# A change to a kernel

A Trainium2 kernel in Tile. Each change is traced through the code before it is run; then its result is given, and at the end why.

## The inputs

From the reference program:

~~~python
D_MODEL = 1024
BATCH = 1
SEQ = 256
DEPTH = 1
CHUNK = 64
Q_BLOCK = 128
MLA_HEADS = 8
Q_LORA = 384
KV_LORA = 256
NOPE_DIM = 64
ROPE_DIM = 32
V_DIM = 64
ROPE_THETA = 10000.0
POOL_WIDTH = 512
POOL_WINDOWS = (2, 4, 8, 16)
N_POOL_GROUPS = len(POOL_WINDOWS)
POOL_GROUP_DIM = POOL_WIDTH // N_POOL_GROUPS
MEM_LEN = 256
MEM_HEADS = 4
MEM_HEAD_DIM = D_MODEL // MEM_HEADS
N_GROUPS = 4
EXPERTS_PER_GROUP = 8
N_EXPERTS = N_GROUPS * EXPERTS_PER_GROUP
EXPERT_FF = 256
TOP_K = 2
EPS = 1e-6
IN_SPLITS = tuple(int(v) for v in np.cumsum([Q_LORA, KV_LORA, ROPE_DIM, POOL_WIDTH, D_MODEL]))
IN_COLS = Q_LORA + KV_LORA + ROPE_DIM + POOL_WIDTH + 2 * D_MODEL
DEPTH_2 = 2
GRID_W = 64
HEAD_DIM = 64
A_Q_HEADS = 8
A_KV_HEADS = 2
A_GROUP = A_Q_HEADS // A_KV_HEADS
B_HEADS = 4
B_V_DIM = 2 * HEAD_DIM
A_WIDTH = A_Q_HEADS * HEAD_DIM
B_WIDTH = B_HEADS * B_V_DIM
A_Q_COLS = A_Q_HEADS * HEAD_DIM
A_KV_COLS = A_KV_HEADS * HEAD_DIM
B_QK_COLS = 2 * B_HEADS * HEAD_DIM
N_BRANCH = 2
def setup_inputs(seed=0):
    out = dict(first_inputs(seed))
    for name, value in second_inputs(seed + 1).items():
        if name != "x":
            out[name + "_2"] = value
    return out
def setup_inputs(seed=0):
    import zlib
    import numpy as np
    out = dict(_drawn_inputs(seed))
    spreads = {}
    factors = {'mix_norm_g': 4.214,
     'q_norm_g': 8.0,
     'kv_norm_g': 7.362,
     'xattn_norm_g': 8.0,
     'mem_norm_g': 7.152,
     'b_router_group': 8.0,
     'b_router_expert': 4.045,
     'final_norm_g': 3.037,
     'ada_b_2': 4.83,
     'norm_g_2': 7.346,
     'qk_g_2': 8.0,
     'lam_p_2': 3.19,
     'subln_g_2': 38.707,
     'b_gate_2': 51.074,
     'final_g_2': 8.304}
    for name, (base, spread) in spreads.items():
        noise = np.random.default_rng([zlib.crc32(name.encode()), seed]).standard_normal(out[name].shape)
        drawn = base * np.exp(spread * noise) if base else spread * noise
        out[name] = __import__('jax').numpy.asarray(drawn.astype(out[name].dtype))
    for name, factor in factors.items():
        out[name] = (out[name] * factor).astype(out[name].dtype)
    return out
~~~

## The kernel

This version passes the check below. Parts that the changes do not touch are left out, as marked.

~~~python
import math
from contextlib import ExitStack
import numpy as np
import concourse.bass as bass
import concourse.tile as tile
from concourse import mybir
from concourse.bass import ds
F32 = mybir.dt.float32
F32R = mybir.dt.float32r
I32 = mybir.dt.int32
AF = mybir.ActivationFunctionType
ALU = mybir.AluOpType
AX = mybir.AxisListType
PSUM = bass.MemoryType.PSUM
P = 128
D = 1024
S = 256
NT = 2
KD = D // P
# ... lines 20 to 25 left out
CAP = 32
# ... lines 27 to 39 left out
def _constants():
# ... lines 41 to 45 left out
    iota = np.broadcast_to(np.arange(CAP, dtype=np.float32), (P, CAP))
    down = np.broadcast_to(np.arange(8, 0, -1, dtype=np.float32), (P, 8))
    blk = np.zeros((P, NGRP, 32), np.float32)
    for j in range(NGRP):
        blk[p, j, EPG * j + p // CAP] = 1.0
    c["moe"] = np.concatenate([tri, iota, blk.reshape(P, -1), down], axis=1)
# ... lines 52 to 72 left out
    row = np.repeat(np.arange(rows), 64) - rows // 2
    col = np.tile(np.arange(64), rows) - 32
    ang = np.stack([row, col], axis=1).astype(np.float32)[:, :, None] * inv[None, None, :]
# ... lines 76 to 98 left out
_ROWS = [
# ... lines 100 to 104 left out
    ("final_norm_g", 1024, lambda i: i["final_norm_g"]),
    ("ffn_norm_g", 1024, lambda i: i["ffn_norm_g"]),
    ("final_g", 1024, lambda i: i["final_g_2"]),
    ("b_router", 36, lambda i: np.concatenate([i["b_router_group"].reshape(-1), i["b_router_expert"].reshape(-1)])),
# ... lines 109 to 128 left out
class Stream:
# ... lines 130 to 134 left out
        self.live = {"raw": 0, "hi": 0, "lo": 0}
# ... lines 136 to 142 left out
        p.raw = K.wpool.tile([P, PIECE], F32, name="w", tag=tag, bufs=self.cap[tag])
# ... lines 144 to 148 left out
        p.hi = K.wpool.tile([P, PIECE], F32R, name="whi", tag="hi", bufs=N_HI)
# ... lines 150 to 153 left out
        p.lo = K.wpool.tile([P, PIECE], F32R, name="wlo", tag="lo", bufs=N_HI)
        K.nc.vector.tensor_sub(p.lo[:, : p.n], p.raw[:, : p.n], p.hi[:, : p.n].bitcast(F32))
        self.live[p.tag] -= 1
        p.raw = None
# ... lines 158 to 160 left out
        order, live, cap = self.order, self.live, self.cap
# ... lines 162 to 214 left out
            self.pos += 1
        p = self.order[self.pos]
        assert p.key == key, (p.key, key)
        self.pump(self.pos)
        self._run_deferred()
        assert (p.raw if p.kind == "R" else p.lo) is not None
        self.pos += 1
        return p
    def done(self, *ps):
        for p in ps:
            if p.kind == "S":
                self.live["hi"] -= 1
                self.live["lo"] -= 1
            else:
                self.live[p.tag] -= 1
            p.raw = p.hi = p.lo = None
        self.pump()
    def _ada(self, p):
        _, l, m, i = p.key
        self.K.ada_piece(l, m, i, p.raw)
        self.live[p.tag] -= 1
        p.raw = None
        if i == KD - 1:
            self.deferred.append((self.clock + 2, (l, m), lambda: self.K.ada_finish(l, m)))
    def ada_need(self, l, m):
        if (l, m) not in self.ada_done:
            if self.rec:
                self.order.append(Piece(("need", l, m), "N", 0, None))
                for i in range(KD):
                    p = Piece(("ada", l, m, i), "A", PIECE, None)
                    self._load(p, "raw")
                    self._ada(p)
            else:
                at = next((i for i, p in enumerate(self.order) if p.key == ("ada", l, m, KD - 1)))
                if self.i_lo <= at:
                    self.pump(at)
            self._run_deferred((l, m))
        return self.ada_done[(l, m)]
def _ada_src(l, m, i):
    return lambda inp: inp["ada_w_2"][l][i * P:(i + 1) * P, m * D:(m + 1) * D]
def plan(order):
    seq = [p for p in order if p.kind != "N"]
    need = {}
    n = 0
    for p in order:
        if p.kind == "N":
            need[p.key[1:]] = n
        else:
            n += 1
    first = next(i for i, p in enumerate(seq) if p.key[0] == "ffn")
    moe = next(i for i, p in enumerate(seq) if p.kind == "R")
    vecs = sorted(need)
    at = []
    early = vecs[:ADA_EARLY]
    k = 0
    tot = KD * len(early)
    for l, m in early:
        for i in range(KD):
            at.append((8 + (moe - 16 - 8) * (k + 1) / tot, (l, m, i)))
            k += 1
    late = vecs[ADA_EARLY:]
    end = need[vecs[-1]] - 24
    tot = KD * len(late)
    k = 0
    for l, m in late:
        for i in range(KD):
            at.append((first + 12 + (end - first - 12) * (k + 1) / tot, (l, m, i)))
            k += 1
    cap = len(seq)
    for i in reversed(range(len(at))):
        l, m, q = at[i][1]
        cap = min(cap, need[(l, m)] - 8 - (KD - 1 - q), at[i][0])
        at[i] = (cap, at[i][1])
    out = []
    j = 0
    for i, p in enumerate(seq):
        while j < len(at) and at[j][0] <= i:
            l, m, q = at[j][1]
            out.append(Piece(("ada", l, m, q), "A", PIECE, _ada_src(l, m, q)))
            j += 1
# ... lines 295 to 301 stand in the diff
        self.ctx = ctx
        e = ctx.enter_context
        self.cpool = e(tc.tile_pool(name="cpool", bufs=1))
        self.wpool = e(tc.tile_pool(name="wpool", bufs=1))
        self.psum = e(tc.tile_pool(name="psum", bufs=1, space=PSUM))
        self._tags = {}
        self.S = Stream(self, order)
        self.noff = 0
        self.order_off = {}
        self._filler, self._filled = [], 0
        self._later = []
    def piece_ap(self, p):
        if self.S.rec:
            return self.a["w"][0: P * p.n].rearrange("(p n) -> p n", p=P)
        if p.kind == "R":
            return self.a["wm"][p.off][:, : p.n]
        return self.a["w"][p.off: p.off + P * p.n].rearrange("(p n) -> p n", p=P)
    def ct(self, shape, dt=F32, name="c", tag=None, bufs=1):
        return self.cpool.tile(shape, dt, name=name, tag=tag or name, bufs=bufs)
    def ps(self, tag, name="ps"):
        bufs = {"acc": 4, "mm": 2, "tr": 2}[tag]
        return self.psum.tile([P, 512], F32, name=name, tag=tag, bufs=bufs)
    def row(self, dst, name, off=0, n=None):
        n = ROW_W[name] if n is None else n
        r = self.a["rows"]
        self.nc.scalar.dma_start(dst, bass.AP(tensor=r.tensor, offset=r.offset + ROW_OFF[name] + off,
                                              ap=[[0, P], [1, n]]))
    def gcol(self, name, i=0, n=1):
        o = COL_OFF[name] + i
        return self.cols[:, o: o + n]
    def mm3(self, out, xh, xl, wh, wl, start, stop):
        mm = self.nc.tensor.matmul
        mm(out, lhsT=xh, rhs=wh, start=start, stop=False)
        mm(out, lhsT=xh, rhs=wl, start=False, stop=False)
        mm(out, lhsT=xl, rhs=wh, start=False, stop=stop)
    def tr(self, out, in_):
        k = in_.shape[0]
        self.nc.tensor.transpose(out, in_, self.ident[:k, :k])
    def rsqrt(self, y, v, t, scale, n=1):
        V = self.nc.vector
        b2 = -((scale / 2) ** (1 / 3))
        b1 = (-b2 / 2) ** (1 / 3)
        b0 = -((b1 / 2) ** (1 / 3))
        magic = 1.5 * 2 ** 23 * (127 - 0.0450466) + 2 ** 23 * math.log2(-b0) - 2 ** 31
        V.tensor_scalar(y.bitcast(I32), v.bitcast(I32), -0.5, float(np.float32(magic)), op0=ALU.mult, op1=ALU.add)
        for b in (b0, b1, b2):
            if n == 1:
                V.scalar_tensor_tensor(t, y, v, y, op0=ALU.mult, op1=ALU.mult)
            else:
                V.tensor_tensor(t, y, y, op=ALU.mult)
                V.tensor_tensor(t, t, v, op=ALU.mult)
            V.scalar_tensor_tensor(y, t, -3.0 * b * b, y, op0=ALU.add, op1=ALU.mult)
    def small(self, n=1, name="sm"):
        return self.cpool.tile([P, 16], F32, name=name, tag="small", bufs=24)[:, :n]
    def ss(self, dst, src, scale=1.0):
        junk = self.ct([P, 512], mybir.dt.bfloat16, name="junk")
        self.nc.scalar.activation(junk[:, : src.shape[1]], src, AF.Square, scale=scale, accum_out=dst)
    def stat(self):
        return self.cpool.tile([P, 16], F32, name="stat", tag="small", bufs=24)
    def rstd(self, st, width, two=True):
        V = self.nc.vector
        if two:
            V.tensor_scalar(st[:, 2:3], st[:, 0:1], st[:, 1:2], EPS * width, op0=ALU.add, op1=ALU.add)
        else:
            V.tensor_scalar(st[:, 2:3], st[:, 0:1], EPS * width, None, op0=ALU.add)
        self.rsqrt(st[:, 3:4], st[:, 2:3], st[:, 4:5], math.sqrt(width))
        return st[:, 3:4]
    def split_T(self, hi, lo, src, gain=None):
        A, V = self.nc.scalar, self.nc.vector
        if gain is None:
            A.activation(hi, src, AF.Copy)
            V.tensor_sub(lo, src, hi.bitcast(F32))
        else:
            A.activation(hi, src, AF.Identity, scale=gain)
            V.scalar_tensor_tensor(lo, src, gain, hi.bitcast(F32), op0=ALU.mult, op1=ALU.subtract)
    def transpose_split(self, hi, lo, src, kts, t, k0=0):
        for b in range(0, kts, 4):
            n = min(4, kts - b)
            o = self.ps("tr")
            for k in range(n):
# ... lines 382 to 400 left out
    def dense(self, name, hi, lo, kt, width, src, evac, cb=512, tag="acc", outer=None, mid=None, pre=None, post=None):
# ... lines 402 to 456 left out
    def ada_piece(self, l, m, i, raw):
        V = self.nc.vector
        if i == 0:
            self.ada_acc = self.ct([P, D], name="adaacc", bufs=2)
# ... lines 461 to 467 left out
    def ada_finish(self, l, m):
        nc = self.nc
        acc = self.ada_accs.pop((l, m))
        if m % 3 == 2:
            r = self.ct([P, D], name="growt", tag="grow", bufs=3)
            self.row(r, "ada_b", (l * 9 + m) * D, D)
            for h in range(2):
                o = self.ps("tr")
                nc.tensor.matmul(o, lhsT=self.ones, rhs=acc[:, h * 512:(h + 1) * 512], start=True, stop=True)
                nc.vector.tensor_add(r[:, h * 512:(h + 1) * 512], r[:, h * 512:(h + 1) * 512], o)
        else:
            r = self.ct([P, KD], name="acolt", tag="acol", bufs=6)
            o = self.ps("tr")
            for k in range(KD):
                nc.tensor.matmul(o[:, k: k + 1], lhsT=acc[:, k * P:(k + 1) * P], rhs=self.ones[:, 0:1],
                                 start=True, stop=True)
            nc.vector.tensor_add(r, o[:, :KD], self.gcol("ada_b", (l * 9 + m) * 8, 8))
# ... lines 485 to 489 left out
        return self.cpool.tile([P, D], dt, name=name, tag="xs", bufs=2)
    def gain_row(self, name):
        r = self.ct([P, D], name="growt", tag="grow", bufs=3)
        self.row(r, name)
        return r
    def build(self):
        nc = self.nc
        a = self.a
        A = nc.scalar
        self.h = [self.ct([P, D], name=f"h{t}") for t in range(NT)]
        self.cst = self.ct([P, 256], name="cst")
        self.ident, self.ones = self.cst[:, 0:128], self.cst[:, 128:256]
        self.cols = self.ct([P, NCOL], name="cols")
        self.xh = self.ct([P, KD, S], F32R, name="xh")
        self.xl = self.ct([P, KD, S], F32R, name="xl")
        self.ada_accs = {}
        self.c_act = self.ct([P, 8], name="c_act")
        nc.sync.dma_start(self.h[0], a["x"][0:P, :])
        n1 = NormGain(self, "mix_norm_g")
# ... lines 509 to 520 left out
        for f in (self.mixer, self.cross, self.moe, self.block2):
# ... lines 522 to 530 left out
    def mixer(self, nrm):
        nc, a = self.nc, self.a
        A, V, T = nc.scalar, nc.vector, nc.tensor
        nxt = None
        with self.phase("mix1") as pool:
# ... lines 536 to 541 left out
            self.row(kvrow, "kv_norm_g")
            self.row(qrow, "q_norm_g")
            pos = self.ct([P, 2], I32, name="pos")
            invf = self.ct([P, 16], name="invf")
            A.dma_start(pos, a["pos"])
            A.dma_start(invf, a["invf"])
            cs = self.ct([P, 2, 2, 16], name="cs")
            rs = nrm.rs
            def tables():
                posf = self.small(2)
                V.tensor_copy(posf, pos)
                ang = self.ct([P, 2, 16], name="ang")
                for t in range(NT):
                    V.tensor_scalar(ang[:, t], invf, posf[:, t: t + 1], None, op0=ALU.mult)
                kk = self.ct([P, 2, 16], name="kk")
# ... lines 557 to 594 left out
            self.run(self.dense("w_kv", self.xh, self.xl, 8, 288, lambda i: w_in(i)[:, 384:672], kvz_ev, cb=288,
                                mid=lambda: nrm.post(1)))
# ... lines 597 to 619 left out
            for t in range(NT):
                kr = kvz[:, t, 256:288].unsqueeze(1)
                o = self.ct([P, 2, 1, 16], name="ro", bufs=2)
# ... lines 623 to 682 left out
                        o = self.ps("tr")
# ... lines 684 to 714 left out
                    o = self.ps("tr")
# ... lines 716 to 725 left out
                ov = self.ps("tr")
# ... lines 727 to 753 left out
            yT = lambda t: self.transpose_split(self.xh, self.xl, ga[t], KD, t)
            self.run(self.dense("w_ab", OT[0], OT[1], 4, 1024, lambda i: i["w_attn_branch"][0], ab_ev, outer=2, post=yT))
            nxt = NormGain(self, "xattn_norm_g")
            self.run(self.dense("w_mo", self.xh, self.xl, 8, 1024, lambda i: i["w_mix_out"][0], self.res_ev(0.5),
                                mid=lambda: yT(1), pre=nxt.pre, post=nxt.post))
            self.flush()
        return nxt
# ... lines 761 to 765 left out
    def cross(self, nrm):
        nc, a = self.nc, self.a
        A, V, T = nc.scalar, nc.vector, nc.tensor
        with self.phase("cross") as pool:
# ... lines 770 to 772 left out
                return pool.tile(shape, F32, name=name, tag="pt", bufs=5)
            mem = s8([P, 2, D], name="mem")
            for t in range(NT):
                A.dma_start(mem[:, t], a["mem"][t * P:(t + 1) * P, :])
            mrow = self.gain_row("mem_norm_g")
            mT = [s8([P, KD, S], F32R, name="mT") for _ in range(2)]
            mrs = [None, None]
            rs = nrm.rs
            mkT = s8([P, KD, S], name="mkT")
            mv = s8([P, 2, D], name="mv")
            def mem_T(t):
                st = self.stat()
                for b in range(2):
                    self.ss(st[:, b:b + 1], mem[:, t, b * 512:(b + 1) * 512])
                V.tensor_tensor(mem[:, t], mem[:, t], mrow, op=ALU.mult)
                mrs[t] = self.rstd(st, D)
                self.defer(1, lambda: self.transpose_split(mT[0], mT[1], mem[:, t], KD, t))
            def to_T(dst, src, t, b):
                o = self.ps("tr")
                for k in range(4):
                    self.tr(o[:, k * P:(k + 1) * P], src[:, k * P:(k + 1) * P])
                V.tensor_copy(dst[:, 4 * b:4 * b + 4, t * P:(t + 1) * P], o.rearrange("p (k c) -> p k c", k=4))
            def T_ev(dst, r, blk):
                def f(t, b, o):
                    k = pt([P, 512], "zT")
                    A.activation(k, o, AF.Identity, scale=r[t])
                    self.defer(2, lambda: to_T(dst, k, t, blk))
                return f
            def v_ev(blk):
                def f(t, b, o):
                    A.activation(mv[:, t, blk * 512:(blk + 1) * 512], o, AF.Identity, scale=mrs[t])
                return f
            qT = s8([P, KD, S], name="qT")
            def proj(b):
                sl = slice(b * 512, (b + 1) * 512)
                sv = slice(D + b * 512, D + (b + 1) * 512)
                return [
                    self.dense(f"w_xq{b}", self.xh, self.xl, 8, 512, lambda i: i["w_xq"][0][:, sl], T_ev(qT, rs, b),
                               mid=(lambda: nrm.post(1)) if b == 0 else None),
                    self.dense(f"w_xk{b}", mT[0], mT[1], 8, 512, lambda i: i["w_xkv"][0][:, sl], T_ev(mkT, mrs, b)),
                    self.dense(f"w_xv{b}", mT[0], mT[1], 8, 512, lambda i: i["w_xkv"][0][:, sv], v_ev(b)),
                ]
            p0 = proj(0)
            self.defer(2, lambda: mem_T(0))
            self.defer(3, lambda: mem_T(1))
            for g in p0:
                self.run(g)
            self._filler = proj(1)
            SC = 1.0 / math.sqrt(256.0)
            OO = s8([P, 2, 4, S], name="OO")
            def scores(hp, t):
                sc = self.ps("mm")
                for u in range(2):
                    for k in range(2):
                        c = 4 * hp + 2 * u + k
                        T.matmul(sc[:, u * S:(u + 1) * S], lhsT=qT[:, c, t * P:(t + 1) * P], rhs=mkT[:, c, :],
                                 start=(k == 0), stop=(k == 1))
                mx = self.small(4, "mx")
                V.tensor_reduce(mx[:, 0:2], sc.rearrange("p (u c) -> p u c", u=2), axis=AX.X, op=ALU.max)
                V.tensor_scalar(mx[:, 0:2], mx[:, 0:2], -SC, None, op0=ALU.mult)
                p = pt([P, 2, S], "p")
                for u in range(2):
                    A.activation(p[:, u], sc[:, u * S:(u + 1) * S], AF.Exp, bias=mx[:, u:u + 1], scale=SC,
                                 accum_out=mx[:, 2 + u:3 + u])
                rc = self.small(2, "rc")
                V.reciprocal(rc, mx[:, 2:4])
                return p, rc
            def values(hp, t, p, rc):
                o = self.ps("tr")
                for u in range(2):
                    for k in range(2):
                        self.tr(o[:, (2 * u + k) * P:(2 * u + k + 1) * P], p[:, u, k * P:(k + 1) * P])
                pT = pt([P, 2, 2, P], "pT")
                V.tensor_copy(pT, o.rearrange("p (u k c) -> p u k c", u=2, k=2))
                self.fill(1)
                ov = self.ps("tr")
                for u in range(2):
                    hd = 2 * hp + u
                    for k in range(2):
                        T.matmul(ov[:, u * S:(u + 1) * S], lhsT=pT[:, u, k], rhs=mv[:, k, hd * S:(hd + 1) * S],
# ... lines 853 to 858 stand in the diff
                self.fill(2)
                values(0, t, *p)
                self.fill(1)
            self.fill_all()
            self.flush()
            wo = {}
            def xo_get(q, b):
                wo[q, b] = self.S.get(("w_xo", q, b), "S", PIECE,
                                      lambda i: _kp(i["w_xo"][0][q * 256:(q + 1) * 256, b * 512:(b + 1) * 512]))
            def part(t, b, kh, o):
                for q in (2 * kh, 2 * kh + 1):
                    if t == 0:
                        xo_get(q, b)
                    p = wo[q, b]
                    for k in range(2):
                        kt = 2 * q + k
                        sk = (slice(None), kt, slice(t * P, (t + 1) * P))
                        sl = slice(k * 512, (k + 1) * 512)
                        self.mm3(o, self.xh[sk], self.xl[sk], p.hi[:, sl], p.lo[:, sl], kt == 0, kt == KD - 1)
                    if t == 1:
                        self.S.done(p)
            def oT(hp, t):
                o = self.ps("tr")
                src = OO[:, t].rearrange("p h c -> p (h c)")
                for k in range(4):
# ... lines 884 to 890 stand in the diff
            for b in range(2):
                part(0, b, 0, acc[b])
            values(1, 0, *p)
            p = scores(1, 1)
            oT(1, 0)
            oT(0, 1)
            for b in range(2):
                part(0, b, 1, acc[b])
                self.res_ev(1.0)(0, b, acc[b])
                nxt.pre(0, b)
            values(1, 1, *p)
            oT(1, 1)
        def tail():
            for b in range(2):
                o = self.ps("acc", "xo")
                for kh in range(2):
                    part(1, b, kh, o)
                    yield
                self.res_ev(1.0)(1, b, o)
                nxt.pre(1, b)
        nxt.tail = tail()
        return nxt
    def moe(self, nrm):
        nc, a, S_ = self.nc, self.a, self.S
        A, V, T = nc.scalar, nc.vector, nc.tensor
        E = 32
        with ExitStack() as es:
            pool = es.enter_context(self.phase("moe"))
            def one(shape, dt=F32, name="m", bufs=1):
# ... lines 920 to 935 stand in the diff
            xnT = x8([P, KD, S], name="xnT")
            xn, rs = nrm.xs, nrm.rs
            G = x8([P, 2, E, CAP], F32R, name="G")
            cw = one([P, 2, E + 1], name="cw")
            cwo = one([P, 2, E], name="cwo")
            msk = one([P, 2, E], F32R, name="msk")
            rts = [one([P, 128], name="rt", bufs=2) for _ in range(NT)]
            def route(t):
                lgo = self.ps("mm")
                for b in range(2):
                    o = self.ps("tr")
                    for k in range(4):
                        kt = 4 * b + k
                        self.tr(o[:, k * P:(k + 1) * P], xn[t][:, kt * P:(kt + 1) * P])
                    A.activation(xnT[:, 4 * b:4 * b + 4, t * P:(t + 1) * P], o.rearrange("p (k c) -> p k c", k=4), AF.Copy)
                for k in range(KD):
                    T.matmul(lgo[:, :36], lhsT=xnT[:, k, t * P:(t + 1) * P], rhs=wr[:, k], start=(k == 0), stop=(k == KD - 1))
                w = rts[t]
                lg, sel, ex = w[:, 0:36], w[:, 36:44], w[:, 44:76].rearrange("p (g e) -> p g e", g=4)
                ohg, key, oh1, oh2, sl2 = w[:, 76:80], w[:, 80:88], w[:, 88:96], w[:, 96:104], w[:, 104:112]
                sc = w[:, 112:128]
                V.scalar_tensor_tensor(lg, lgo[:, :36], rs[t], br, op0=ALU.mult, op1=ALU.add)
                def first_max(oh, x, n, m):
                    V.tensor_reduce(m, x, axis=AX.X, op=ALU.max)
                    V.scalar_tensor_tensor(key[:, :n], x, m, down[:, :n], op0=ALU.is_equal, op1=ALU.mult)
                    V.tensor_reduce(sc[:, 15:16], key[:, :n], axis=AX.X, op=ALU.max)
                    V.tensor_scalar(oh, key[:, :n], sc[:, 15:16], None, op0=ALU.is_equal)
                first_max(ohg, lg[:, 0:4], 4, sc[:, 0:1])
                V.tensor_scalar(sc[:, 1:2], sc[:, 0:1], -1.0, None, op0=ALU.mult)
                A.activation(sc[:, 4:8], lg[:, 0:4], AF.Exp, bias=sc[:, 1:2], accum_out=sc[:, 2:3])
                V.tensor_tensor(ex, lg[:, 4:36].rearrange("p (g e) -> p g e", g=4),
                                ohg.unsqueeze(2).to_broadcast([P, 4, 8]), op=ALU.mult)
                V.tensor_reduce(sel, ex.rearrange("p g e -> p e g"), axis=AX.X, op=ALU.add)
                first_max(oh1, sel, 8, sc[:, 8:9])
                V.scalar_tensor_tensor(sl2, oh1, -3.0e38, sel, op0=ALU.mult, op1=ALU.add)
                first_max(oh2, sl2, 8, sc[:, 9:10])
                gb = ohg.unsqueeze(2).to_broadcast([P, 4, 8])
                V.tensor_add(sel, oh1, oh2)
                V.tensor_tensor(msk[:, t].rearrange("p (g e) -> p g e", g=4), gb,
                                sel.unsqueeze(1).to_broadcast([P, 4, 8]), op=ALU.mult)
                V.tensor_tensor(sc[:, 10:11], sc[:, 9:10], sc[:, 8:9], op=ALU.subtract)
                A.activation(sc[:, 11:12], sc[:, 10:11], AF.Exp)
                V.scalar_tensor_tensor(sc[:, 12:13], sc[:, 11:12], 1.0, sc[:, 2:3], op0=ALU.add, op1=ALU.mult)
                V.reciprocal(sc[:, 13:14], sc[:, 12:13])
                V.scalar_tensor_tensor(key, oh2, sc[:, 11:12], oh1, op0=ALU.mult, op1=ALU.add)
                V.tensor_scalar(key, key, sc[:, 13:14], None, op0=ALU.mult)
                V.tensor_tensor(cw[:, t, :E].rearrange("p (g e) -> p g e", g=4), gb,
                                key.unsqueeze(1).to_broadcast([P, 4, 8]), op=ALU.mult)
                A.activation(cw[:, t, E:], rs[t], AF.Copy)
            hi = [self.xh.rearrange("p k s -> p (k s)")[:, t * D:(t + 1) * D] for t in range(NT)]
            lo = [self.xl.rearrange("p k s -> p (k s)")[:, t * D:(t + 1) * D] for t in range(NT)]
            for _ in range(MOE_R0):
                next(nrm.tail)
            with self.tc.high_priority(MOE_RP):
                route(0)
            self.run(nrm.tail)
            with self.tc.high_priority(MOE_RP):
                route(1)
            for t in range(NT):
                A.activation(hi[t], xn[t], AF.Copy)
                V.tensor_sub(lo[t], xn[t], hi[t].bitcast(F32))
            rko = self.ps("acc", "rk")
            T.matmul(rko[:, 0:32], lhsT=trr, rhs=msk[:, 0], start=True, stop=True)
            T.matmul(rko[:, 32:64], lhsT=onr, rhs=msk[:, 0], start=True, stop=False)
            T.matmul(rko[:, 32:64], lhsT=trr, rhs=msk[:, 1], start=False, stop=True)
            T.matmul(rko[:, 64:96], lhsT=onr, rhs=msk[:, 0], start=True, stop=False)
            T.matmul(rko[:, 64:96], lhsT=onr, rhs=msk[:, 1], start=False, stop=True)
            rk = one([P, 2, E], name="rk2")
            off = one([P, 2, E], name="off")
            V.tensor_scalar(off, msk.bitcast(F32), -1000.0, 1000.0, op0=ALU.mult, op1=ALU.add)
            V.tensor_tensor(rk, rko[:, 0:64].rearrange("p (t e) -> p t e", t=2), off, op=ALU.add)
            total = one([P, 1], name="total")
            V.tensor_reduce(total, rko[:, 64:96], axis=AX.X, op=ALU.max)
            Gr = G.rearrange("p t e s -> p t (e s)")
            Gf = G.bitcast(F32).rearrange("p t e s -> p t (e s)")
            xg = []
            def overflow():
                cnti = one([P, 1], I32, name="cnti")
                V.tensor_copy(cnti, total)
                V.tensor_scalar(cwo, rk, float(CAP) - 0.5, None, op0=ALU.is_ge)
                V.tensor_tensor(cwo, cwo, cw[:, :, :E], op=ALU.mult)
                self.overflow(xnT, cwo, rs, cnti, pool)
            def gather(q):
                for t in range(NT):
                    es = slice(8 * q, 8 * q + 8)
                    V.tensor_tensor(G[:, t, es], rk[:, t, es].unsqueeze(2).to_broadcast([P, 8, CAP]),
                                    iota.unsqueeze(1).to_broadcast([P, 8, CAP]), op=ALU.is_equal)
                x = x8([P, KD, 2 * P], name="xg")
                xg.append(x)
                gs = [Gr[:, t, q * 256:(q + 1) * 256] for t in range(NT)]
                for k2 in range(KD // 2):
                    o = self.ps("tr")
# ... lines 1028 to 1039 left out
            cws, rss = one([P, NGRP], name="cws"), one([P, NGRP], name="rss")
            cwt = one([P, 2, E], name="cwt")
            def slot_weights(q):
                o = self.ps("tr")
# ... lines 1044 to 1056 left out
                o = self.ps("tr")
# ... lines 1058 to 1079 left out
            for j in range(NGRP):
                gu = self.ps("mm")
                for k in range(KD):
                    for h in range(2):
                        p = S_.get(("gu", j, k, h), "R", PIECE, src(j, h, "gu", k))
                        for e in (2 * h, 2 * h + 1):
                            c = (j % 2) * P + e * CAP
                            T.matmul(gu[e * CAP:(e + 1) * CAP, :], lhsT=xg[j // 2][:, k, c:c + CAP],
                                     rhs=p.raw[:, (e % 2) * 512:(e % 2 + 1) * 512], start=(k == 0), stop=(k == KD - 1),
                                     tile_position=(0, e * CAP))
# ... lines 1090 to 1096 left out
                si = one([P, FB], name="si")
                A.activation(si, gu[:, :FB], AF.Silu, scale=rss[:, j:j + 1])
                hid = one([P, FB], name="hid")
# ... lines 1100 to 1102 left out
                o = self.ps("tr")
                for k in range(2):
                    self.tr(o[:, k * P:(k + 1) * P], hid[:, k * P:(k + 1) * P])
                hT = one([P, 2, P], name="hT")
                V.tensor_copy(hT, o[:, :256].rearrange("p (k c) -> p k c", k=2))
                ys = [self.ps("tr", "y"), self.ps("mm", "y")]
                yh, yl = self.xs_tile(F32R, "yh"), self.xs_tile(F32R, "yl")
                prev = (yh, yl)
                for b in range(2):
                    for k, h in ((0, 0), (0, 1), (1, 0), (1, 1)):
                        p = S_.get(("dn", j, k, b, h), "R", PIECE, src(j, h, "dn", k, b))
                        for e in (2 * h, 2 * h + 1):
                            T.matmul(ys[b][e * CAP:(e + 1) * CAP, :], lhsT=hT[:, k, e * CAP:(e + 1) * CAP],
                                     rhs=p.raw[:, (e % 2) * 512:(e % 2 + 1) * 512], start=(k == 0), stop=(k == 1),
                                     tile_position=(0, e * CAP))
                        S_.done(p)
                    sl = slice(b * 512, (b + 1) * 512)
                    with self.tc.high_priority(MOE_URG if j == NGRP - 1 else 0):
                        A.activation(yh[:, sl], ys[b], AF.Copy)
                        V.tensor_sub(yl[:, sl], ys[b], yh[:, sl].bitcast(F32))
                        if j == NGRP - 1:
                            combine(j, yh, yl, (b,))
                            for t in range(NT):
                                self.res_ev(1.0)(t, b, acc[t][b])
                                fin.pre(t, b)
                if j == OVF_AT:
                    overflow()
            if self.stop != "moe":
                with self.tc.high_priority(MOE_URG):
                    fin.post(0)
        return fin
    def overflow(self, xnT, cwo, rs, cnti, pool):
        nc, a = self.nc, self.a
        A, V, T = nc.scalar, nc.vector, nc.tensor
# ... lines 1137 to 1142 left out
        with self.tc.If(n > CAP):
            with self.tc.For_i(0, NGRP, 1) as j:
                for e in range(EPG):
# ... lines 1146 to 1150 left out
                    for t in range(NT):
                        for k in range(KD):
                            if k % 2 == 0:
                                load(k // 2)
                            T.matmul(gu, lhsT=xnT[:, k, t * P:(t + 1) * P], rhs=w[:, k % 2], start=(k == 0),
                                     stop=(k == KD - 1))
# ... lines 1157 to 1168 left out
    def res_gate(self, t, b, o, row, f):
        V = self.nc.vector
        tmp = self.ct([P, 512], name="rg", tag="xf", bufs=2)
        sl = slice(b * 512, (b + 1) * 512)
        V.scalar_tensor_tensor(tmp, o, f, row[:, sl], op0=ALU.mult, op1=ALU.mult)
        V.tensor_add(self.h[t][:, sl], self.h[t][:, sl], tmp)
    def block2(self, nrm):
        for l in range(DEPTH2):
            last = l == DEPTH2 - 1
            nrm = self.ffn(l, 0, nrm, lambda: NormMod(self, l, 1))
            if self.stop == f"ffn{l}0":
                return
            nrm = self.mix2(l, nrm, lambda: NormMod(self, l, 2))
            if self.stop == f"mix{l}":
                return
            nrm = self.ffn(l, 1, nrm, (lambda: NormOut(self, "final_g")) if last else (lambda: NormMod(self, l + 1, 0)))
            if self.stop == f"ffn{l}1":
                return
        return nrm
    def ffn(self, l, w, nrm, nxt):
        nc, S_ = self.nc, self.S
        A, V, T = nc.scalar, nc.vector, nc.tensor
        with self.phase(f"ffn{l}{w}") as pool:
# ... lines 1192 to 1199 left out
            def gu_part(o, t, q, p):
                for k in range(2):
                    kt = 2 * q + k
                    sl = (slice(None), kt, slice(t * P, (t + 1) * P))
                    self.mm3(o, self.xh[sl], self.xl[sl], p.hi[:, k * 512:(k + 1) * 512],
                             p.lo[:, k * 512:(k + 1) * 512], kt == 0, kt == KD - 1)
# ... lines 1206 to 1213 left out
                o = self.ps("tr")
# ... lines 1215 to 1235 left out
            for t in range(NT):
# ... lines 1237 to 1245 left out
                if t == 0:
                    nrm.post(1)
# ... lines 1248 to 1283 left out
            nx = nxt()
            row = S_.ada_need(l, 3 * i3 + 2)
            def fin(t):
                for b in range(2):
                    self.res_gate(t, b, acc[t][b], row, 0.5)
                    nx.pre(t, b)
            fin(0)
# ... lines 1291 to 1297 left out
            fin(1)
        return nx
    def mix2(self, l, nrm, nxt):
        nc, a, S_ = self.nc, self.a, self.S
        A, V, T = nc.scalar, nc.vector, nc.tensor
        lam_init = 0.8 - 0.6 * float(np.exp(-0.3 * l))
        with self.phase(f"mix2{l}") as pool:
# ... lines 1305 to 1308 left out
            def one(shape, dt=F32, name="m", bufs=1):
                return pool.tile(shape, dt, name=name, tag=name, bufs=bufs)
            cst = one([P, 128], name="cst2")
            A.dma_start(cst, a["mix2"][:, 0:128])
            cs = cst.rearrange("p (t j a b) -> p t j a b", t=2, j=2, a=2)
            dist = pt([P, 512], "dist")
            A.dma_start(dist, a["mix2"][:, 128:640])
            g2 = one([P, 128], name="g2")
            self.row(g2, "qk_g", l * 128, 128)
            lp = pt([P, 256], "lp")
            self.row(lp, "lam_p", l * 256, 256)
            distr = one([P, 2, S], F32R, name="distr")
            diag = one([P, 4, P], F32R, name="diag")
            tab = one([P, 512], name="tab").rearrange("p (t j c a u b) -> p t j c a u b", t=2, j=2, c=2, a=2, u=2)
# ... lines 1323 to 1350 left out
                o = self.ps("tr")
# ... lines 1352 to 1358 left out
            self.run(self.dense(("qkd", l), self.xh, self.xl, 8, 1024, lambda i: w_in(i)[:, 768:1792], d_ev, outer=2,
                                mid=lambda: nrm.post(1)))
            tables()
            vd = s4([P, 2, 512], name="vd")
            va = one([P, 2, 128], name="va")
            qaT = s4([P, 4, S], name="qaT")
            kaT = one([P, 2, S], name="kaT")
            st = [one([P, 4, 10], name="st10", bufs=2) for _ in range(NT)]
# ... lines 1367 to 1400 left out
            def gate_ev(dst, off):
                hold = {}
                def f(t, b, o):
                    if t == 0:
                        hold[b] = pool.tile([P, 512], F32, name="bg", tag="bg", bufs=1)
                        self.row(hold[b], "b_gate", l * 2048 + off + b * 512, 512)
# ... lines 1407 to 1426 left out
            st4 = [one([P, 4, 4], name="st4", bufs=2) for _ in range(NT)]
# ... lines 1428 to 1439 left out
                o = self.ps("tr")
# ... lines 1441 to 1469 left out
                ov = self.ps("tr")
# ... lines 1471 to 1485 left out
                o = self.ps("tr")
# ... lines 1487 to 1509 left out
                ov = self.ps("tr")
# ... lines 1511 to 1549 left out
            yT = lambda t: self.transpose_split(self.xh, self.xl, ga[t], KD, t)
            self.run(self.dense(("ba", l), yaT[0], yaT[1], 4, 1024, lambda i: i["w_ba_2"][l], a_ev, outer=2, post=yT))
            row = S_.ada_need(l, 5)
            nx = nxt()
            def o_ev(t, b, o):
                self.res_gate(t, b, o, row, 0.5)
# ... lines 1556 to 1564 left out
class NormGain:
    def __init__(self, K, name):
        self.K = K
        self.g = K.gain_row(name)
        self.xs, self.st, self.rs = [None] * NT, [None] * NT, [None] * NT
    @urgent
    def pre(self, t, b):
        K = self.K
        if b == 0:
            self.xs[t] = K.xs_tile()
            self.st[t] = K.stat()
        sl = slice(b * 512, (b + 1) * 512)
        K.nc.vector.tensor_tensor(self.xs[t][:, sl], K.h[t][:, sl], self.g[:, sl], op=ALU.mult)
        K.ss(self.st[t][:, b:b + 1], K.h[t][:, sl])
        if b == 1:
            self.rs[t] = K.rstd(self.st[t], D)
    @urgent
    def post(self, t):
        K = self.K
        K.transpose_split(K.xh, K.xl, self.xs[t], KD, t)
        self.xs[t] = None
# ... lines 1586 to 1606 left out
class NormMod:
# ... lines 1608 to 1624 left out
    def post(self, t):
        K = self.K
        A, V = K.nc.scalar, K.nc.vector
# ... lines 1628 to 1630 left out
        for b in range(2):
            o = K.ps("tr")
# ... lines 1633 to 1635 left out
            xf = K.ct([P, 4, P], name="xf", tag="xf", bufs=2)
# ... lines 1637 to 1647 left out
class NormFinal(NormMod):
    def __init__(self, K, name, l, i):
        super().__init__(K, l, i)
        self.g = K.gain_row(name)
    @urgent
    def pre(self, t, b):
        K = self.K
        V = K.nc.vector
        if b == 0:
            self.st[t] = K.stat()
        st = self.st[t]
        hs = K.h[t][:, b * 512:(b + 1) * 512]
        K.ss(st[:, b:b + 1], hs)
        V.tensor_tensor(hs, hs, self.g[:, b * 512:(b + 1) * 512], op=ALU.mult)
        K.ss(st[:, 5 + b:6 + b], hs)
        if b == 1:
            r = K.rstd(st, D)
            V.tensor_scalar(st[:, 5:6], st[:, 5:6], st[:, 6:7], r, op0=ALU.add, op1=ALU.mult)
            V.tensor_scalar(st[:, 7:8], st[:, 5:6], r, EPS * D, op0=ALU.mult, op1=ALU.add)
            K.rsqrt(st[:, 8:9], st[:, 7:8], st[:, 9:10], math.sqrt(D))
            V.tensor_tensor(st[:, 10:11], st[:, 8:9], r, op=ALU.mult)
            self.scaled(t, st[:, 10:11])
            K.nc.scalar.activation(K.h[t][:, :512], K.h[t][:, :512], AF.Copy, scale=r)
            V.tensor_scalar(K.h[t][:, 512:], K.h[t][:, 512:], r, None, op0=ALU.mult)
_FIXED = [
    ("x", (S, D)), ("mem", (S, D)), ("cols", (P, NCOL)), ("rows", (NROW,)), ("pool_w", (4, P, P)), ("w_router", (D, 36)),
# ... lines 1674 to 1722 left out
~~~

## The check

Each version is built for the chip and then run in the instruction-level simulator with its race detector on. The run must end, and the outputs must be finite and agree with the reference within bounds. A version can fail by a data race, a semaphore race, a deadlock, NaN or inf, wrong values, a read of memory that it has not written, or a refusal by the build. The simulator fills memory that was never written with NaN and refuses most reads of bytes that still belong to an earlier tile. Tile gives a tile its slot at its first write; tiles of one tag take their slots in the order in which the code first writes them, while other ready work may be reordered; a deadlock over slots is found when the kernel is built.

## Change 1, to the kernel above

~~~diff
--- before.py
+++ after.py
@@ -295,7 +295,7 @@
         out.append(Piece(p.key, p.kind, p.n, p.src))
     assert j == len(at)
     return out
-ADA_EARLY = 6
+ADA_EARLY = 2
 class Kernel:
     def __init__(self, ctx, tc, aps, order, stop=None):
         self.tc, self.nc, self.a, self.stop = tc, tc.nc, aps, stop
@@ -853,6 +853,14 @@
                                  start=(k == 0), stop=(k == 1))
                 V.tensor_tensor(OO[:, t, 2 * hp:2 * hp + 2], ov.rearrange("p (u c) -> p u c", u=2),
                                 rc.unsqueeze(2).to_broadcast([P, 2, S]), op=ALU.mult)
+            nxt = NormGain(self, "ffn_norm_g")
+            n = 128 + CAP + 256 + 8
+            m = self.ct([P, n + KD * 36 + 36], name="mcst")
+            nxt.cst, nxt.wr, nxt.br = m[:, :n], m[:, n:n + KD * 36].rearrange("p (k n) -> p k n", k=KD), m[:, n + KD * 36:n + KD * 36 + 36]
+            A.dma_start(nxt.cst, a["moe"])
+            A.dma_start(nxt.wr, a["w_router"].rearrange("(k p) n -> p k n", p=P))
+            self.row(nxt.br, "b_router")
+            nxt.fin = NormFinal(self, "final_norm_g", 0, 0)
             self.fill(2)
             for t in range(NT):
                 p = scores(0, t)
@@ -884,7 +892,6 @@
                     self.tr(o[:, k * P:(k + 1) * P], src[:, (4 * hp + k) * P:(4 * hp + k + 1) * P])
                 sl = (slice(None), slice(4 * hp, 4 * hp + 4), slice(t * P, (t + 1) * P))
                 self.split_T(self.xh[sl], self.xl[sl], o.rearrange("p (k c) -> p k c", k=4))
-            nxt = NormGain(self, "ffn_norm_g")
             p = scores(1, 0)
             oT(0, 0)
             acc = [self.ps("acc", "xo") for _ in range(2)]
@@ -920,16 +927,10 @@
                 return pool.tile(shape, dt, name=name, tag=name, bufs=bufs)
             def x8(shape, dt=F32, name="x8"):
                 return pool.tile(shape, dt, name=name, tag="x8", bufs=5)
-            fin = NormFinal(self, "final_norm_g", 0, 0)
-            cst = one([P, 128 + CAP + 256 + 8], name="mcst")
-            A.dma_start(cst, a["moe"])
+            fin, cst, wr, br = nrm.fin, nrm.cst, nrm.wr, nrm.br
             tri, iota = cst[:, 0:128], cst[:, 128:128 + CAP]
             down = cst[:, 128 + CAP + 256:]
             blk = cst[:, 128 + CAP:128 + CAP + 256].rearrange("p (j e) -> p j e", j=NGRP)
-            wr = one([P, KD, 36], name="wr")
-            A.dma_start(wr, a["w_router"].rearrange("(k p) n -> p k n", p=P))
-            br = one([P, 36], name="br")
-            self.row(br, "b_router")
             trr, onr = one([P, P], F32R, name="trr"), one([P, P], F32R, name="onr")
             A.activation(trr, tri, AF.Copy)
             A.activation(onr, self.ones, AF.Copy)
~~~

### Trace

1. Diff in order.
 - Hunk 1: `ADA_EARLY` 6 to 2, so `plan` splits the sorted vectors differently.
 - Hunk 2: in `cross`, before `self.fill(2)`, it creates `NormGain("ffn_norm_g")` (tag `grow`, 3 slots), an `mcst` tile in `cpool` (one slot), three loads on the scalar queue, and `NormFinal("final_norm_g", 0, 0)` (a second `grow` tile, plus whatever `NormMod.__init__` asks for).
 - Hunk 3: removes the later `NormGain`.
 - Hunk 4: `moe` drops its own `fin`, `mcst`, `wr` and `br`, and takes them from `nrm`.

2. Shapes of `mcst`. n = 128 + 32 + 256 + 8 = 424. KD*36 = 288, plus 36 gives 748 columns. `cst` is columns 0:424, `wr` 424:712 viewed as [128, 8, 36], `br` 712:748. The host array is tri 128, iota 32, blk 8*32 = 256 (if NGRP is 8), down 8, which is 424. The old code used the same widths. The router source view is [128, 8, 36], matching `wr`. The three writes are disjoint and cover all 748 columns. The tile holds F32 throughout, as before, and each start is a multiple of 4 bytes.

3. Who reads these bytes first? `trr` is an activation from `tri`, `route` reads `wr[:, k]`, `br` and `down`, and `gather` reads `iota`. All are traced after the loads into the same tile, under views of the same tile, so Tile's recorded dependencies supply the waits. `mcst` has one allocation and no second user of its tag among the printed lines. It sits in `cpool`, so closing the `cross` phase does not free it. That closes the lifetime question.

4. Names. `nxt` in `cross` is now bound before the definitions of `part` and `tail`, and the later uses `nxt.pre(0, b)`, `nxt.tail = tail()` and `return nxt` meet the same object. `moe` receives it as `nrm`, so `nrm.fin`, `nrm.cst`, `nrm.wr` and `nrm.br` exist. The local names `n` and `m` are not used by the printed closures of `cross`. `CAP` and `KD` are module names.

5. Can the `grow` tag with three slots deadlock? First writes now run mix_norm_g, xattn_norm_g, mem_norm_g, ffn_norm_g, final_norm_g.
 - ffn takes a slot whose last reads were mix's `pre` calls, long traced.
 - final needs another. xattn's reads are its `pre` calls, issued by the `w_mo` dense inside `mixer`. mem's reads are in `mem_T(0)` and `mem_T(1)`, deferred by 2 and 3 during `p0`, so they are traced in the `p0` runs.

 At the new point the live rows are ffn and final, with one slot spare.

6. What of the adaptive rows, where `m % 3 == 2` takes a `grow` slot? With the value 6, the vectors (0,2) and (0,5) would be early and would join ffn and final: four live rows. The reads of `ffn` come later in `nxt.pre`, while the reads of (0,2) wait for the first ffn block, so that arrangement would be dangerous. With the value 2, early is `vecs[:2]`, which is (0,0) and (0,1) if the unseen `NormMod` requests them; both are `acol`. This closes for the early part.

7. The late part: (0,2) is the first late vector and is placed from `first + 12` onwards unless its need caps it. With 18 vectors, 16 are late, or 128 pieces. (0,8) is the seventh late vector and falls near 44 percent of the block2 span, while (0,2) is last read at the end of the first of six sub-blocks. Suppose (0,2), (0,5) and (0,8) overlap: that is three rows, which fit. A fourth, (1,2), is the tenth late vector at about 62 percent, by which time (0,2) is finished. final_norm_g is last read by `fin.pre` in `moe`. Could a cap pull (0,2) to (0,4) back into `moe`? Then live rows are at most final and (0,2), with ffn already finished after `nrm.tail`, so three slots suffice. The exact sub-block lengths are left out.

8. The `acol` tag has six slots. (0,0) and (0,1) are live up to `fin.post`, (0,3) and (0,4) follow, then (0,6) and (0,7): six at most. Fewer early vectors lower that count before `moe`.

9. Does `plan` still place (0,0) and (0,1) before their need, at index N? For (0,1), q = 7 gives at most N - 8 and q = 0 at most N - 15. For (0,0), the running `cap` is at most N - 15 for all eight. The reversed loop keeps the list monotone, so `while ... at[j][0] <= i` emits each piece before item N. The recording pass traverses the same code, so the N marker stands where the call is. N lies after the mixer pieces and `p0`, well above 15. In `ada_need`, `pump(at)` covers the last ada piece, and `_run_deferred((l, m))` runs its finish. Bunching up to nine ada pieces together uses `adaacc` with two slots, for (0,0) then (0,1), each finished in turn. The body of `pump` is left out.

10. Can `ada_finish` interrupt an open PSUM tile? The new constructor calls precede `fill(2)` and `scores`, so no `tr` tile of `values` is open there. Inside `values`, `self.fill(1)` sits after the copy to `pT` and before `ov` is taken. With two `tr` slots, a finish there takes one with its reader behind it. Its `o[:, k:k+1]` matmuls each have start and stop, so clearing bits over the bank harms no partial sum: the Trainium skill's PSUM page says `first_mm` clears bits and not data.

11. Could the scalar queue stall on the moved DMAs? For its slot, `row` for ffn and final waits for the vector reads of older rows, traced before and depending on nothing later. `mcst` waits for no slot. No cycle.

12. Space. Old: 1696 + 1152 + 144 = 2992 bytes per partition in the `moe` phase only. New: 748*4 = 2992 bytes in `cpool` throughout. `moe` is neutral, while the mixer, `cross` and the block2 phases gain about 3 KiB. The stream caps and several phase pools are left out, so the total cannot be formed against the roughly 208 KiB usable. This remains an open risk.

13. Values: the same rows, the same constants, the same arithmetic. Changing when the adaptive vectors are computed leaves each sum as it was, since `ada_piece` runs i = 0..7 in the order of the plan.

14. Weighing: no certain fault appears. The riskiest new access is the early final_norm_g write into a third-slot row, closed by xattn's and mem's finished reads and by `early = vecs[:ADA_EARLY]` with 2, which keeps the gating rows out. What remains is the unseen space total. The forecast is a pass.

Verdict before the run: it passes the check (chance of passing: 80 in 100).

### Result

The version passed the check.

## Why change 1 passed

A near version deadlocked:

~~~text
DeadlockException: Deadlock detected!
Tile growt_2333 (needed by I-2334, InstDMACopy from kernel.py::327) is waiting for a slot of tag 'grow' of pool 'cpool' (bufs=3); all of that tag's slots are held by growt_1420, growt_2141, growt_2147.
Tile ps_2393 (needed by I-2394, InstMatmult from kernel.py::339) is waiting for a slot of tag 'tr' of pool 'psum' (bufs=2); all of that tag's slots are held by ps_2335, ps_2338.
Tile w_2695 (needed by I-2696, InstDMACopy from kernel.py::144) is waiting for a slot of tag 'hi' of pool 'wpool' (bufs=8); all of that tag's slots are held by whi_2445, whi_2463, whi_2505, whi_2517, whi_2529, whi_2541, whi_2593, whi_2605.
[cut]
~~~

From that version to this one:

~~~diff
--- before.py
+++ after.py
@@ -296,5 +296,5 @@
     assert j == len(at)
     return out
-ADA_EARLY = 6
+ADA_EARLY = 2
 class Kernel:
     def __init__(self, ctx, tc, aps, order, stop=None):
~~~

The tightest place is tag `grow`, with three slots. In `cross` the change creates the `ffn_norm_g` and `final_norm_g` rows before `self.fill(2)`. The first is read only by `nxt.pre`, the second only by `fin.pre` in `moe`.

`ada_finish` takes a `grow` row when `m % 3 == 2`. With `early = vecs[:ADA_EARLY]` and the value 2, only (0, 0) and (0, 1) are early, and both take `acol`. (0, 2) and (0, 5) join the late list.

With 6 they were early. The message fits four rows: growt_1420 is likely (0, 2), growt_2141 and growt_2147 the two norm rows, and growt_2333 likely (0, 5). Its load cannot get a slot, so its two `tensor_add` calls cannot run. The `tr` tiles ps_2335 and ps_2338, likely the `o` of each half, stay held. ps_2393 cannot start, and the later work that would read the ffn row stalls, as does the weight stream at w_2695.

The rule comes from the code and the message: a slot is freed only when all accesses to its tile are done, and they must not lie behind the tile that waits. Before this change `NormGain` stood later in `cross` and `NormFinal` in `moe`, so (0, 2) and (0, 5) never met both rows this early.

On a chip. No chip run of this version is shown, and a pass in the simulator leaves that open.

The trace in hindsight. Step 6 decided it: it counted four live rows at the value 6 and named the reads of `ffn` as coming later, which is the near version's deadlock. It did not follow the wait on into the two `tr` slots.

Recounted: 16 late vectors and 128 pieces, (0, 8) at 7/16, (1, 2) at 10/16, caps N - 8 and N - 15, 748 columns and 2992 bytes.

The pass settles the space doubt of step 12 and the slot doubts of steps 7 to 9. Steps 6 to 9 rested partly on `NormMod.__init__`, `pump` and the sub-block lengths, which are left out.

To carry over. When a change creates long-lived rows earlier, count every tile of their tag that scheduled background work also takes there, and check that the readers that free a slot do not lie behind the tile that waits.
